# A change to a kernel

A Trainium2 kernel in Tile. Each change is traced through the code before it is run; then its result is given, and at the end why.

## The inputs

From the reference program:

~~~python
D_MODEL = 2048
BATCH = 1
SEQ = 512
DEPTH = 1
PLE_DIM = 256
ATTN_WIDTH = D_MODEL // 2
CONV_WIDTH = D_MODEL - ATTN_WIDTH
HEAD_DIM = 64
N_Q_HEADS = ATTN_WIDTH // HEAD_DIM
N_KV_HEADS = 4
GQA_GROUP = N_Q_HEADS // N_KV_HEADS
KV_WIDTH = N_KV_HEADS * HEAD_DIM
WINDOW = 128
BLOCK = 128
ROT_DIM = HEAD_DIM // 4
ROPE_THETA = 500000.0
CONV_K = 3
CONV_GROUPS = 16
EPS = 1e-6
NEG_INF = -1e30
SEG_WIDTHS = (ATTN_WIDTH, KV_WIDTH, KV_WIDTH, ATTN_WIDTH,
              CONV_WIDTH, CONV_WIDTH, CONV_WIDTH, CONV_WIDTH)
IN_WIDTH = sum(SEG_WIDTHS)
SPLITS = [int(v) for v in np.cumsum(SEG_WIDTHS)[:-1]]
kernel_name = "hymba_swa_sink_shortconv_ple"
_drawn_inputs = setup_inputs
def setup_inputs(seed: int = 0) -> dict:
    key = jax.random.key(seed)
    ks = jax.random.split(key, 16)
    f32 = jnp.float32
    nrm = lambda k, shape, scale: jax.random.normal(k, shape, f32) * scale
    return {
        "x": nrm(ks[0], (BATCH, SEQ, D_MODEL), 1.0),
        "p": nrm(ks[1], (DEPTH, BATCH, SEQ, PLE_DIM), 1.0),
        "norm_gain": 1.0 + nrm(ks[2], (DEPTH, D_MODEL), 0.02),
        "w_in": nrm(ks[3], (DEPTH, D_MODEL, IN_WIDTH), D_MODEL ** -0.5),
        "q_norm_gain": 1.0 + nrm(ks[4], (DEPTH, HEAD_DIM), 0.02),
        "k_norm_gain": 1.0 + nrm(ks[5], (DEPTH, HEAD_DIM), 0.02),
        "attn_sinks": nrm(ks[6], (DEPTH, N_Q_HEADS), 0.5),
        "conv_w": nrm(ks[7], (DEPTH, CONV_K, CONV_WIDTH), CONV_K ** -0.5),
        "w_out": nrm(ks[8], (DEPTH, D_MODEL, D_MODEL), D_MODEL ** -0.5),
        "ple_gate_norm_gain": 1.0 + nrm(ks[9], (DEPTH, D_MODEL), 0.02),
        "w_ple_gate": nrm(ks[10], (DEPTH, D_MODEL, D_MODEL), D_MODEL ** -0.5),
        "b_ple_gate": nrm(ks[11], (DEPTH, D_MODEL), 0.01),
        "w_ple_proj": nrm(ks[12], (DEPTH, PLE_DIM, D_MODEL), PLE_DIM ** -0.5),
        "ple_norm_gain": 1.0 + nrm(ks[13], (DEPTH, D_MODEL), 0.02),
    }
def setup_inputs(seed=0):
    import zlib
    import numpy as np
    out = dict(_drawn_inputs(seed))
    spreads = {}
    factors = {'norm_gain': 3.79,
     'q_norm_gain': 180.33,
     'k_norm_gain': 154.707,
     'attn_sinks': 200.0,
     'ple_gate_norm_gain': 200.0,
     'b_ple_gate': 200.0,
     'ple_norm_gain': 200.0}
    for name, (base, spread) in spreads.items():
        noise = np.random.default_rng([zlib.crc32(name.encode()), seed]).standard_normal(out[name].shape)
        drawn = base * np.exp(spread * noise) if base else spread * noise
        out[name] = __import__('jax').numpy.asarray(drawn.astype(out[name].dtype))
    for name, factor in factors.items():
        out[name] = (out[name] * factor).astype(out[name].dtype)
    return out
~~~

## The kernel

This version passes the check below. Parts that the changes do not touch are left out, as marked.

~~~python
from contextlib import ExitStack
import numpy as np
import concourse.bass as bass
import concourse.tile as tile
from concourse import mybir
from concourse._compat import with_exitstack
F32 = mybir.dt.float32
F32R = mybir.dt.float32r
AF = mybir.ActivationFunctionType
ALU = mybir.AluOpType
P = 128
T = 512
D = 2048
KT = D // P
NB = T // P
HD = 64
NH = 16
NKV = 4
ROT = 16
EPS = 1e-6
NEG = -1e30
TQ, TK, TV, TGA, TCB, TCC, TCH, TGC = 0, 8, 10, 12, 20, 28, 36, 44
NIN = 52
def f32(ap):
    return ap.bitcast(F32)
@with_exitstack
def hymba_layer(ctx: ExitStack, tc: tile.TileContext, io):
    nc = tc.nc
    PSUM = bass.MemoryType.PSUM
    ctx.enter_context(tc.manual_schedule(engines={mybir.EngineType.PE}))
    const = ctx.enter_context(tc.tile_pool(name="const", bufs=1))
    dram = ctx.enter_context(tc.tile_pool(name="dram", bufs=1, space=bass.MemoryType.DRAM))
    small = ctx.enter_context(tc.tile_pool(name="small", bufs=4))
    rowp = ctx.enter_context(tc.tile_pool(name="rowp", bufs=4))
    big = ctx.enter_context(tc.tile_pool(name="big", bufs=31))
    ps_t = ctx.enter_context(tc.tile_pool(name="ps_t", bufs=2, space=PSUM))
    wide = ctx.enter_context(ExitStack())
    wsp = wide.enter_context(tc.tile_pool(name="wsp", bufs=4, side="right"))
    wraw = wide.enter_context(tc.tile_pool(name="wraw", bufs=3, side="right"))
    hsp = wide.enter_context(tc.tile_pool(name="hsp", bufs=32, side="right"))
    ps_s = wide.enter_context(tc.tile_pool(name="ps_s", bufs=1, space=PSUM))
    ps_o = wide.enter_context(tc.tile_pool(name="ps_o", bufs=1, space=PSUM))
    ps_m = wide.enter_context(tc.tile_pool(name="ps_m", bufs=1, space=PSUM))
    ps_g_stack = ctx.enter_context(ExitStack())
    ps_g = ps_g_stack.enter_context(tc.tile_pool(name="ps_g", bufs=2, space=PSUM, side="right"))
    def cload(name, shape):
        t = const.tile(shape, F32, name=name)
        nc.gpsimd.dma_start(t, io[name])
        return t
    order = [TQ + i for i in range(8)]
# ... lines 51 to 53 left out
    E_AT = (0, 2, 4, 6)
# ... lines 55 to 62 left out
    RAW_AHEAD, SPLIT_AHEAD = 2, 3
    xt = []
    def load_x():
        xt.append(big.tile([P, T], F32, tag="big", name="x"))
        nc.sync.dma_start(xt[-1], io["x"][len(xt) - 1])
    def fetch(s):
        for j in range(min(s // 2 + RAW_AHEAD + 1, len(jobs))):
            if j not in raws:
                raws[j] = wraw.tile([P, 8, P], F32, name="raw")
                if j < 8:
                    for c in (slice(0, 4), slice(4, 8)):
                        load_x()
                        nc.sync.dma_start(raws[j][:, c], jobs[j][:, c])
                else:
                    nc.sync.dma_start(raws[j], jobs[j])
    def want(s, ahead):
        fetch(s)
        ahead = ahead if s > 5 else 0
        for j in range(min(s + ahead + 1, 2 * len(jobs))):
            if j not in splits:
                raw = raws[j // 2][:, (j % 2) * 4 : (j % 2) * 4 + 4]
                wh = wsp.tile([P, 4, P], F32R, name="wh")
                wl = wsp.tile([P, 4, P], F32R, name="wl")
                nc.scalar.copy(wh, raw)
                nc.vector.tensor_tensor(wl, raw, f32(wh), op=ALU.subtract)
                splits[j] = (wh, wl)
        return splits[s]
    def split_tile(src, scale=None, name="s", pool=None):
        pool, tag = (big, "big") if pool is None else (pool, "h")
        h = pool.tile([P, T], F32R, tag=tag, name=name + "h")
        l = pool.tile([P, T], F32R, tag=tag, name=name + "l")
        if scale is None:
            nc.scalar.copy(h, src)
            nc.vector.tensor_tensor(l, src, f32(h), op=ALU.subtract)
        else:
            nc.scalar.activation(h, src, AF.Copy, scale=scale)
            nc.vector.scalar_tensor_tensor(l, src, scale, f32(h), op0=ALU.mult, op1=ALU.subtract)
        return h, l
    later = []
    clock = [0]
    def at(when, fn):
        later.append((when, len(later), fn))
    def tick():
        clock[0] += 1
        for item in sorted(x for x in later if x[0] <= clock[0]):
            later.remove(item)
            item[2]()
    def flush():
        while later:
            tick()
    def mm3(ps, wh, wl, ah, al, first, last):
        nc.tensor.matmul(ps, wh, ah, start=first, stop=False)
        nc.tensor.matmul(ps, wh, al, start=False, stop=False)
        nc.tensor.matmul(ps, wl, ah, start=False, stop=last)
    job = [0]
    def next_job(ahead=SPLIT_AHEAD):
        job[0] += 1
        return want(job[0] - 1, ahead)
    def gemm_tile(acts, mid=None):
        ps = ps_g.tile([P, T], F32, name="psg")
        for k in range(KT):
            if k == KT // 2 and mid:
                mid()
            if k % 4 == 0:
                wh, wl = next_job()
            ah, al = acts[k]
            mm3(ps, wh[:, k % 4, :], wl[:, k % 4, :], ah, al, k == 0, k == KT - 1)
            if k % 2:
                tick()
        return ps
    const.tile([P, 8], F32, name="pad")
    half_neg = const.tile([P, 32], F32, name="half_neg")
    nc.vector.memset(half_neg, -0.5)
    zeros = big.tile([P, P], F32, tag="big", name="zeros")
    nc.vector.memset(zeros, 0.0)
    nc.scalar.activation(half_neg[:, 31:], zeros[:, :1], AF.Copy, bias=-0.5)
    warm_ps = ps_o.tile([P, P], F32, name="pso")
    for _ in range(10):
        nc.tensor.matmul(warm_ps, zeros, zeros, start=True, stop=True)
    ind = const.tile([P, 2 * P], F32R, name="ind")
    for c in range(2):
        nc.vector.tensor_copy(ind[:, c * P : (c + 1) * P], zeros)
    norm_g = const.tile([P, KT], F32, name="norm_gain")
    nc.sync.dma_start(norm_g, io["norm_gain"])
    ident = cload("ident", [P, P])
    gate_g = cload("ple_gate_norm_gain", [P, KT])
# ... lines 149 to 151 left out
    nsink = const.tile([P, NH], F32, name="nsink")
    def half_sums(pm, hl, t, first, last):
        w = ind[:, P - 2 * t : 2 * P - 2 * t]
        nc.tensor.matmul(pm, w, hl[0], start=first, stop=False)
        nc.tensor.matmul(pm, w, hl[1], start=False, stop=last)
    def take_rows(pm, rows):
        sb = big.tile([rows, T], F32, tag="big", name="rowsum")
        nc.scalar.copy(sb, pm[:rows])
        return sb
    def to_tokens(sb):
        rows = sb.shape[0]
        pt = ps_m.tile([P, T], F32, name="psm")
        out = pt[:, : NB * rows].rearrange("p (b r) -> p b r", r=rows)
        for b in range(NB):
            nc.tensor.transpose(out[:, b, :], sb[:, b * P : (b + 1) * P], ident[:rows, :rows])
        return out
    def rstd(ms, n, out):
        nc.vector.tensor_scalar(ms, ms, 1.0 / n, EPS, op0=ALU.mult, op1=ALU.add)
        width = int(np.prod(ms.shape[1:]))
        e = half_neg[:, :width]
        if len(ms.shape) == 3:
            e = e.rearrange("p (a b) -> p a b", a=ms.shape[1])
        nc.gpsimd.tensor_tensor(out, ms, e, op=ALU.pow)
    tok = {}
    def token_rstd(name, sq, out, when):
        def sums():
            pm = ps_o.tile([P, T], F32, name="pso")
            half_sums(pm, hl, 0, True, True)
            tok["s"] = take_rows(pm, 2)
        def turn():
            ms = small.tile([P, NB], F32, name="ms")
            nc.vector.tensor_reduce(ms, to_tokens(tok["s"]), axis=mybir.AxisListType.X, op=ALU.add)
            r = tok[name] = const.tile([P, NB], F32, name="r_" + name)
            rstd(ms, D, r)
            tok["rb"] = big.tile([P, NB, P], F32, tag="big", name="rb")
            nc.vector.tensor_copy(tok["rb"], r.unsqueeze(2).broadcast_to([P, NB, P]))
        def rows():
            pb = ps_m.tile([P, T], F32, name="psm")
            for b in range(NB):
                nc.tensor.transpose(pb[:, b * P : (b + 1) * P], tok["rb"][:, b, :], ident)
            nc.scalar.copy(out, pb)
# ... lines 193 to 195 left out
    acc = rowp.tile([P, T], F32, tag="rows", name="acc_x")
    hs = []
    head = ExitStack()
    head.enter_context(tc.manual_schedule(engines={mybir.EngineType.Activation, mybir.EngineType.DVE}))
    k_ps = ps_s.tile([P, 4, 2 * P], F32, name="pss").rearrange("p (t a) b -> p t (a b)", t=2)
    kv_ps = [k_ps[:, 0], k_ps[:, 1]] + [ps_t.tile([P, T], F32, name="pst") for _ in range(2)]
    for k in range(KT):
# ... lines 203 to 214 left out
        else:
            sq = big.tile([P, T], F32, tag="big", name="sq_x")
# ... lines 217 to 222 left out
    rx = rowp.tile([P, T], F32, tag="rows", name="rows_x")
    rx2 = rowp.tile([P, T], F32, tag="rows", name="rows_xx")
    rx2_tok = const.tile([P, NB], F32, name="rx2_tok")
    def x_squared():
        nc.vector.tensor_tensor(rx2_tok, tok["x"], tok["x"], op=ALU.mult)
        nc.vector.tensor_tensor(rx2, rx, rx, op=ALU.mult)
# ... lines 229 to 231 left out
    mixraw = [None] * 16
    with ExitStack() as att:
        tab = att.enter_context(tc.tile_pool(name="tab", bufs=1))
        ap = att.enter_context(tc.tile_pool(name="ap", bufs=2))
        cw = att.enter_context(tc.tile_pool(name="cw", bufs=2))
        mask = tab.tile([P, 2 * P], F32, name="mask")
        nc.gpsimd.dma_start(mask, io["mask"])
        cos = tab.tile([P, T], F32, name="cos")
        sin = tab.tile([P, T], F32, name="sin")
# ... lines 241 to 244 left out
        vv = tab.tile([P, NB, NKV, 2, HD], F32R, name="vv")
        nscale = tab.tile([P, NB, NH], F32, name="nscale")
        def squares(ps):
            sq = big.tile([P, T], F32, tag="big", name="sqh")
            nc.scalar.activation(sq, ps, AF.Square)
            return sq
        def head_scale(rows, out):
            shape = [P, NB, rows.shape[0]]
            ms = small.tile(shape, F32, name="msh")
            nc.vector.tensor_tensor(
                ms, to_tokens(rows), rx2_tok.unsqueeze(2).broadcast_to(shape), op=ALU.mult
            )
            rstd(ms, HD, ms)
            nc.vector.tensor_tensor(out, ms, tok["x"].unsqueeze(2).broadcast_to(shape), op=ALU.mult)
        def rotate(ps, g):
            t1 = big.tile([P, T], F32, tag="big", name="rot")
            sh = cw.tile([P, T], F32, tag="cw", name="shf", bufs=4)
            nc.vector.stream_shuffle(sh, ps, shuf)
            nc.vector.scalar_tensor_tensor(t1, ps, g[:, 0:1], cos, op0=ALU.mult, op1=ALU.mult)
            nc.vector.scalar_tensor_tensor(sh, sh, g[:, 1:2], sin, op0=ALU.mult, op1=ALU.mult)
            nc.vector.tensor_tensor(t1, t1, sh, op=ALU.add)
            return t1
# ... lines 267 to 269 left out
        rk = small.tile([P, NB, NKV], F32, name="rk")
        rbs = []
        def sum_k():
            pm = ps_o.tile([P, T], F32, name="pso")
            for t in range(2):
                half_sums(pm, sqs[t], t, t == 0, t == 1)
            tok["k"] = take_rows(pm, 4)
        def scale_k():
            head_scale(tok["k"], rk)
            for t in range(2):
                r = rk[:, :, 2 * t : 2 * t + 2]
                rbs.append(big.tile([P, NB, 2, HD], F32, tag="big", name="rkb"))
                nc.vector.tensor_copy(rbs[t], r.unsqueeze(3).broadcast_to([P, NB, 2, HD]))
        def finish_k(t):
            pb = ps_m.tile([P, T], F32, name="psm")
# ... lines 285 to 288 left out
            for hf in range(2):
                j = 2 * t + hf
                own, oth = slice(hf * HD, hf * HD + HD), slice((1 - hf) * HD, (1 - hf) * HD + HD)
                khh[j] = big.tile([P, T], F32R, tag="big", name="khh")
                kll[j] = big.tile([P, T], F32R, tag="big", name="kll")
# ... lines 294 to 301 left out
        for t in range(2):
            def scale_v(t=t):
                vt = tok["v", t] = big.tile([P, T], F32, tag="big", name="vt")
                nc.vector.tensor_tensor(vt, kv_ps[2 + t], rx, op=ALU.mult)
            def finish_v(t=t):
                vt = tok["v", t]
                pb = ps_m.tile([P, T], F32, name="psm")
                for b in range(NB):
                    nc.tensor.transpose(pb[:, b * P : (b + 1) * P], vt[:, b * P : (b + 1) * P], ident)
                src = pb.rearrange("p (b j d) -> p b j d", b=NB, j=2)
                hi, lo = vv[:, :, 2 * t : 2 * t + 2, 0, :], vv[:, :, 2 * t : 2 * t + 2, 1, :]
                nc.scalar.copy(hi, src)
                nc.vector.tensor_tensor(lo, src, f32(hi), op=ALU.subtract)
# ... lines 315 to 317 left out
        def q_tile(t):
            ps = gemm_tile(hs)
            sq = split_tile(squares(ps))
            def sum_q():
                if t % 4 == 0:
                    tok["q"] = ps_o.tile([P, T], F32, name="pso")
                half_sums(tok["q"], sq, t % 4, t % 4 == 0, t % 4 == 3)
                if t % 4 == 3:
                    tok["q"] = take_rows(tok["q"], 8)
            def scale_q():
                sl = nscale[:, :, 2 * t - 6 : 2 * t + 2]
                head_scale(tok["q"], sl)
                nc.vector.tensor_scalar(sl, sl, -(HD**-0.5), None, op0=ALU.mult)
# ... lines 331 to 334 left out
            for hf in range(2):
                own, oth = slice(hf * HD, hf * HD + HD), slice((1 - hf) * HD, (1 - hf) * HD + HD)
                st = big.tile([P, T], F32R, tag="big", name="qst")
# ... lines 338 to 340 left out
        def attention(j, n, when):
            lo = 0 if n else P
            cell = {}
            def scores():
                sc = ps_s.tile([P, 4, 2 * P], F32, name="pss")
# ... lines 346 to 350 left out
                t = ap.tile([P, 4, 2 * P], F32, name="prob")
                negm = small.tile([P, 4], F32, name="negm")
                sums = small.tile([P, 4], F32, name="sums")
                sk = small.tile([P, 4], F32, name="sk")
# ... lines 355 to 372 left out
            def turn():
                cell["pt"] = []
                for kt in range(lo // P, 2):
                    pt_ = ps_t.tile([P, T], F32, name="pst")
                    for r in range(4):
                        nc.tensor.transpose(
                            pt_[:, r * P : (r + 1) * P], cell["t"][:, r, kt * P : (kt + 1) * P], ident
                        )
                    h = ap.tile([P, T], F32R, name="pth_a", bufs=2)
                    l = ap.tile([P, T], F32R, name="ptl_a", bufs=2)
                    nc.scalar.copy(h, pt_)
                    nc.vector.tensor_tensor(l, pt_, f32(h), op=ALU.subtract)
                    cell["pt"].append((n - 1 + kt, h, l))
            def values():
                po = ps_o.tile([P, 4, P], F32, name="pso")
# ... lines 388 to 392 left out
                up = cw.tile([P, 4, P], F32, tag="cw", name="up", bufs=4)
                nc.scalar.copy(up[HD:], po[HD:])
                for r in range(4):
                    m = 2 * j + r // 2
                    if mixraw[m] is None:
                        mixraw[m] = big.tile([P, T], F32, tag="big", name="attn")
# ... lines 399 to 410 left out
        for i in range(8):
            ps = gemm_tile(hs)
            zc = cw.tile([P, T], F32, tag="cw", name="zc", bufs=4)
            nc.vector.tensor_tensor(zc, ps, rx2, op=ALU.mult)
            ps = gemm_tile(hs)
            u = cw.tile([P, T + 2], F32, tag="u", name="u", bufs=2)
            nc.gpsimd.memset(u[:, 0:2], 0.0)
            nc.vector.tensor_tensor(u[:, 2:], ps, zc, op=ALU.mult)
            y = big.tile([P, T], F32, tag="big", name="yconv")
            nc.vector.tensor_scalar(y, u[:, 0:T], convw[:, 0, i : i + 1], None, op0=ALU.mult)
            for s in (1, 2):
                nc.vector.scalar_tensor_tensor(
                    y, u[:, s : s + T], convw[:, s, i : i + 1], y, op0=ALU.mult, op1=ALU.add
                )
            ps = gemm_tile(hs)
            nc.vector.tensor_tensor(y, ps, y, op=ALU.mult)
            nc.vector.tensor_tensor(y, y, rx, op=ALU.mult)
            mixraw[8 + i] = y
        flush()
    fx = ctx.enter_context(tc.tile_pool(name="fx", bufs=21, reuse_waits="tile"))
    homes = {"big": big, "rows": rowp, "fx": fx}
    room = {"big": 0, "rows": 0, "fx": 0}
    tt, stt = nc.vector.tensor_tensor, nc.vector.scalar_tensor_tensor
    def slot(name, home=None):
        if home is None:
            home = max(room, key=room.get)
            assert room[home] > 0
            room[home] -= 1
        return home, homes[home].tile([P, 2, 2 * P], F32R, tag=home, name=name)
    def make_forms(raw, tmp, name, pick=lambda: None):
        out, g = {}, {}
        def one(key, src):
            s = slot(name, pick())
            h, l = s[1][:, 0], s[1][:, 1]
            nc.scalar.copy(h, src)
            tt(l, src, f32(h), op=ALU.subtract)
            out[key] = ([s[0]], h, l)
        def two(keys, src):
            hs_, ls_ = slot(name, pick()), slot(name, pick())
            h, l = (s[1].rearrange("p a b -> p (a b)") for s in (hs_, ls_))
            nc.scalar.copy(h, src)
            tt(l, src, f32(h), op=ALU.subtract)
            for i, key in enumerate(keys):
                half = slice(i * 2 * P, (i + 1) * 2 * P)
                out[key] = ([hs_[0], ls_[0]] if i else [], h[:, half], l[:, half])
        def block(i, j):
            return raw[j][:, i * 2 * P : (i + 1) * 2 * P]
        def g1():
            g["57"] = tmp()
            tt(g["57"][:, : 2 * P], block(1, 1), block(1, 0), op=ALU.subtract)
            one(1, block(0, 0))
        def g5():
            one(5, g["57"][:, : 2 * P])
        def g63():
            g["63"] = tmp()
            g6, g3 = g["63"][:, : 2 * P], g["63"][:, 2 * P :]
            stt(g6, block(0, 0), -1.0, g["57"][:, : 2 * P], op0=ALU.mult, op1=ALU.subtract)
            stt(g3, block(0, 1), -1.0, g6, op0=ALU.mult, op1=ALU.subtract)
        def f63():
            two((6, 3), g["63"])
        def g7():
            tt(g["57"][:, 2 * P :], block(0, 0), block(1, 0), op=ALU.subtract)
            one(7, g["57"][:, 2 * P :])
        def f24():
            two((2, 4), raw[1])
        return out, [g1, g5, g63, f63, g7, f24]
    def btile(name):
        return big.tile([P, T], F32, tag="big", name=name)
    pts = []
    for k in range(2):
        pt = btile("pt")
        nc.gpsimd.dma_start(pt, io["p"][k])
        pts.append(split_tile(pt, name="pts"))
    esq = const.tile([P, NB, 4], F32, name="esq")
    e_dram = [[dram.tile([P, 2, T], F32, name=f"e{t}{n}") for n in range(4)] for t in range(2)]
    def e_block(n):
        pg = btile("pg")
        nc.gpsimd.dma_start(pg, io["ple_norm_gain"][:, n * T : (n + 1) * T])
        ws = [next_job(ahead) for ahead in (2, 1)]
        for t in range(NB):
            ps = ps_t.tile([P, T], F32, name="pst")
            for k, (wh, wl) in enumerate(ws):
                wh, wl = (w.rearrange("p a b -> p (a b)") for w in (wh, wl))
                h, l = (a[:, t * P : (t + 1) * P] for a in pts[k])
                for i, (a, w) in enumerate(((h, wh), (l, wh), (h, wl))):
                    nc.tensor.matmul(ps, a, w, start=k == 0 and i == 0, stop=k == 1 and i == 2)
            e = btile("e")
            nc.scalar.activation(e, ps, AF.Square, accum_out=esq[:, t, n : n + 1])
            e = btile("e")
            tt(e, ps, pg, op=ALU.mult)
            nc.gpsimd.dma_start(e_dram[t // 2][n][:, t % 2], e)
    mixf = []
    def gate_rows(i, ps):
        s = btile("gate") if i < 13 else rowp.tile([P, T], F32, tag="rows", name="gate")
        tt(s, ps, rx, op=ALU.mult)
        nc.scalar.activation(s, s, AF.Silu)
        return s
    for i in range(16):
        ps = gemm_tile(hs, mid=(lambda i=i: e_block(E_AT.index(i))) if i in E_AT else None)
        if i == 15:
            break
        tt(mixraw[i], gate_rows(i, ps), mixraw[i], op=ALU.mult)
        if i % 2:
            home = "fx" if i < 6 else "big"
            tmp = btile if i < 12 else lambda name: rowp.tile([P, T], F32, tag="rows", name=name)
            out, work = make_forms(mixraw[i - 1 : i + 1], lambda: tmp("g"), "mix", lambda: home)
            for piece in work:
                piece()
            mixf.append(out)
    wide.close()
    def inv_rms(sq, name):
        ms = small.tile([P, NB], F32, name="ms")
        nc.vector.tensor_reduce(ms, sq, axis=mybir.AxisListType.X, op=ALU.add)
        r = const.tile([P, NB], F32, name="r_" + name)
        rstd(ms, D, r)
        return r
    r_e = inv_rms(esq, "e")
    ps_abc = [ctx.enter_context(tc.tile_pool(name=f"ps_{i}", bufs=1, space=PSUM, reuse_waits="tile")) for i in range(2)]
    quad = ctx.enter_context(tc.tile_pool(name="quad", bufs=4, side="right", reuse_waits="tile"))
    wx = ctx.enter_context(tc.tile_pool(name="wx", bufs=4, side="right", reuse_waits="tile"))
    wy = ctx.enter_context(tc.tile_pool(name="wy", bufs=4, side="right", reuse_waits="tile"))
    spl = ctx.enter_context(tc.tile_pool(name="spl", bufs=3, side="right", reuse_waits="tile"))
    ws_ = ctx.enter_context(tc.tile_pool(name="ws", bufs=2, side="right", reuse_waits="tile"))
    io_p = ctx.enter_context(tc.tile_pool(name="io_p", bufs=6, side="right", reuse_waits="tile"))
    E = mybir.EngineType
    ctx.enter_context(tc.manual_schedule(engines={E.PE, E.Activation, E.DVE, E.SP, E.Pool}))
    def itile(name):
        return io_p.tile([P, T], F32, tag="io", name=name)
    def qtile(name):
        return quad.tile([P, 2, T], F32, tag="q", name=name)
    groups = [(io["w_out"], 0), (io["w_out"], 1), (io["w_ple_gate"], 0), (io["w_ple_gate"], 1)]
    chunks = [(0, 1, 2, 3), (0, 1, 2, 3), (0, 1, 3, 2), (0, 1, 3, 2)]
    T1_BY_DMA = {(1, c) for c in range(4)} | {(2, c) for c in (0, 1, 3)}
    steps = []
    for g in range(4):
        c0, c1, c2, c3 = chunks[g]
        if g in (0, 3):
            order = [(f, c) for c in chunks[g] for f in (1, 5)]
        elif g == 1:
            order = [(f, c) for f in (1, 5) for c in chunks[g]]
        else:
            order = [(f, c) for f in (1, 5) for c in (c0, c1, c2)] + [(1, c3), (5, c3)]
        order += [(f, c) for c in chunks[g] for f in (6, 3)]
        order += [(7, c) for c in chunks[g]]
        order += [(f, c) for c in chunks[g] for f in (2, 4)]
        steps += [(g, f, c) for f, c in order]
    steps[-3], steps[-2] = steps[-2], steps[-3]
    at_step = {s: i for i, s in enumerate(steps)}
    PER = len(steps) // 4
    loads = {wx: [], wy: [], ws_: []}
    for g in range(4):
        w, n = groups[g]
        by = sorted(chunks[g], key=lambda c: at_step[g, 1, c])
        loads[wx] += [((g, "x", c), w[n, 0, 0, c], at_step[g, 1, c], at_step[g, 4, c]) for c in by]
        loads[wy] += [((g, "y", c), w[n, 0, 1, c], at_step[g, 5, c], at_step[g, 7, c]) for c in by]
        for r, f0, f in ((1, 6, 3), (0, 2, 4)):
            loads[ws_] += [((g, "s", r, c), w[n, 1, r, c], at_step[g, f0, c], at_step[g, f, c]) for c in chunks[g]]
    got, weights = {}, []
    held = {pool: [] for pool in loads}
    SLOTS = {wx: 4, wy: 4, ws_: 2}
    def load_more():
        while True:
            ready = [
                (loads[p][0][2], i) for i, p in enumerate(loads)
                if loads[p] and (len(held[p]) < SLOTS[p] or held[p][-SLOTS[p]] < len(weights))
            ]
            if not ready:
                return
            pool = list(loads)[min(ready)[1]]
            key, src, _, last = loads[pool].pop(0)
            held[pool].append(last)
            t = got[key] = pool.tile([P, 2, T], F32, tag="w", name="w" + key[1])
            nc.sync.dma_start(t, src)
    def add_block(t, g, r, c):
        w, n = groups[g]
        nc.gpsimd.dma_start(t, w[n, r, 1, c], accum_op=ALU.add)
    def prepare(upto):
        while len(weights) <= min(upto, len(steps) - 1):
            load_more()
            g, f, c = steps[len(weights)]
            x = got[g, "x", c]
            if f == 5 and (g, c) not in T1_BY_DMA:
                tt(x, x, got[g, "y", c], op=ALU.add)
            if f in (6, 4):
                tt(x, x, got[g, "s", 1 if f == 6 else 0, c], op=ALU.add)
            src = {3: lambda: got[g, "s", 1, c], 2: lambda: got[g, "s", 0, c], 7: lambda: got[g, "y", c]}.get(f, lambda: x)()
            wl = spl.tile([P, 2, T], F32R, name="wl")
            wh = spl.tile([P, 2, T], F32R, name="wh")
            nc.scalar.copy(wh, src)
            tt(wl, src, f32(wh), op=ALU.subtract)
            weights.append((wh, wl))
            if f == 1 and (g, c) in T1_BY_DMA:
                add_block(x, g, 0, c)
        load_more()
    before, after = {}, {}
    def soon(table, s, fn, *args):
        table.setdefault(s, []).append((fn, args))
    def forms_at(target, j, raw, name, when, tmp=None, pick=lambda: None):
        target[j], work = make_forms(raw, tmp or (lambda: itile("g")), name, pick)
        for s, piece in zip(when, work):
            soon(after, s, piece)
    psum = {}
    def run_step(s, forms):
        g, f, c = steps[s]
        for fn, args in before.pop(s, ()):
            fn(*args)
        prepare(s + 2)
        acc = {1: "a", 6: "a", 7: "a", 4: "a", 5: "b", 3: "b", 2: "c"}[f]
        start = f in (1, 5, 2)
        mine = [x for x in steps if x[:2] == (g, f)]
        first, last = c == mine[0][2], c == mine[-1][2]
        if start and first:
            psum[g, acc] = ps_abc[("abc".index(acc) + g) % 3].tile([P, 2, T], F32, name="psp")
        ps = psum[g, acc]
        wh, wl = weights[s]
        def products(t, f=f, c=c, wh=wh, wl=wl, first=first, last=last):
            for i in range(2):
                _, h, l = forms[2 * c + i][f]
                h, l = (a[:, t * P : (t + 1) * P] for a in (h, l))
                for n, (a, w) in enumerate(((h, wh), (l, wh), (h, wl))):
                    nc.tensor.matmul(
                        ps[:, t], a, w[:, i], start=start and first and i == 0 and n == 0,
                        stop=last and i == 1 and n == 2, skip_group_check=not start,
                    )
        if s == len(steps) - 2:
            tail_products.append(products)
            products(0)
        elif s == len(steps) - 1:
            products(0)
            tail_products[0](1)
            products(1)
        else:
            for t in range(2):
                products(t)
        if g % 2:
            for i in range(2):
                for home in forms[2 * c + i][f][0]:
                    room[home] += 1
        while s in after:
            for fn, args in after.pop(s):
                fn(*args)
    tail_products = []
    x2_dram = [[dram.tile([P, 2, T], F32, name=f"x2{t}{n}") for n in range(4)] for t in range(2)]
    x2sq = const.tile([P, NB, 4], F32, name="x2sq")
    tokens = io["x_tok"].rearrange("b p n -> p b n")
    def part(ap, t, n):
        return ap[:, 2 * t : 2 * t + 2, n * T : (n + 1) * T]
    x2q = {}
    def out_group(g):
        s0 = g * PER
        def new(t, n):
            x2q[t, 2 * g + n] = qtile("x2")
            return x2q[t, 2 * g + n]
        def take(t, n, acc, sign):
            nc.scalar.activation(new(t, n), psum[g, acc], AF.Copy, scale=sign)
        def join(t, n, acc, op):
            q = x2q[t, 2 * g + n]
            tt(q, q, psum[g, acc], op=op)
        def add_x(t, n):
            nc.gpsimd.dma_start(x2q[t, 2 * g + n], part(tokens, t, 2 * g + n), accum_op=ALU.add)
        def load_x(t, n):
            nc.sync.dma_start(new(t, n), part(tokens, t, 2 * g + n))
        def done(t, n):
            x = x2q[t, 2 * g + n]
            for b in range(2):
                nc.scalar.activation(
                    itile("junk"), x[:, b], AF.Square, accum_out=x2sq[:, 2 * t + b, 2 * g + n : 2 * g + n + 1]
                )
            nc.gpsimd.dma_start(x2_dram[t][2 * g + n], x)
        a1 = max(at_step[g, 1, c] for c in range(4))
        soon(before, a1 + 1, take, 0, 0, "a", 1.0)
        soon(after, a1 + 1, add_x, 0, 0)
        soon(before, s0 + 8, take, 1, 1, "b", -1.0)
        soon(after, s0 + 8, add_x, 1, 1)
        soon(before, s0 + 15, take, 0, 1, "a", -1.0)
        soon(after, s0 + 16, join, 0, 1, "b", ALU.subtract)
        soon(after, s0 + 17, add_x, 0, 1)
        soon(after, s0 + 18, load_x, 1, 0)
        soon(before, s0 + 20, join, 1, 1, "a", ALU.subtract)
        soon(after, s0 + 20, done, 1, 1)
        soon(after, s0 + 22, done, 0, 1)
        soon(after, s0 + 27, join, 0, 0, "c", ALU.add)
        soon(after, s0 + 28, join, 1, 0, "a", ALU.add)
        soon(after, s0 + 28, done, 0, 0)
        soon(after, s0 + 29, done, 1, 0)
    gatef, turned = {}, {}
    def reload(t, n):
        x2q[t, n] = qtile("x2")
        nc.sync.dma_start(x2q[t, n], x2_dram[t][n])
    def turn(j, t):
        src = x2q[t, j // 2]
        pt = ps_t.tile([P, 2, 2, P], F32, name="pst")
        for i in range(2):
            for b in range(2):
                f = (2 * j + i) % 4
                nc.tensor.transpose(pt[:, i, b], src[:, b, f * P : (f + 1) * P], ident)
        if j not in turned:
            turned[j] = [itile("x2t") for _ in range(2)]
        for i in range(2):
            nc.scalar.activation(
                turned[j][i][:, t * 2 * P : (t + 1) * 2 * P], pt[:, i].rearrange("p b t -> p (b t)"),
                AF.Copy, scale=gate_g[:, 2 * j + i : 2 * j + i + 1],
            )
    def x2_forms(j, when):
        forms_at(gatef, j, turned[j], "x2s", when)
    s1, s2 = PER, 2 * PER
    for j, when, start in (
        (0, (4, 5), (5, 6, 6, 7, 8, 9)),
        (1, (7, 8), (9, 10, 10, 11, 12, 13)),
        (2, (12, 14), (14, 15, 16, 16, 17, 17)),
        (3, (13, 15), (18, 18, 18, 19, 19, 20)),
        (6, (23, 21), (24, 24, 25, 25, 26, 26)),
        (7, (24, 22), (27, 27, 28, 28, 29, 29)),
        (4, (30, 30), (31, 31, 31, 32, 32, 32)),
        (5, (31, 32), (33, 33, 33, 34, 34, 34)),
    ):
        for t in range(2):
            soon(after, s1 + when[t], turn, j, t)
        soon(after, s1 + max(when), x2_forms, j, [s1 + s for s in start])
    soon(after, s1 + 9, reload, 0, 1)
    soon(after, s1 + 10, reload, 1, 1)
    r_2, n_2 = [], []
    def token_scale():
        r_2.append(inv_rms(x2sq, "x2"))
        n_2.append(const.tile([P, NB], F32, name="nr_x2"))
        nc.vector.tensor_scalar(n_2[0], r_2[0], -1.0, None, op0=ALU.mult)
    soon(after, s2 + 3, token_scale)
    out = io["out"].rearrange("b p n -> p b n")
    def gate_group(g):
        s0 = g * PER
        q, ext = {}, {}
        def column(r, t, b):
            return r[:, 2 * t + b : 2 * t + b + 1]
        def load_b():
            ext["b"] = itile("gb")
            nc.sync.dma_start(ext["b"], io["b_ple_gate"][2 * (g - 2)][:, 0])
        def take(t, n, acc, r):
            q[t, n] = qtile("z")
            for b in range(2):
                nc.scalar.activation(q[t, n][:, b], psum[g, acc][:, b], AF.Copy, scale=column(r[0], t, b))
        def add_b(t, n):
            nc.gpsimd.dma_start(q[t, n], io["b_ple_gate"][2 * (g - 2) + n], accum_op=ALU.add)
        def join(t, n, acc, r):
            z = q[t, n]
            for b in range(2):
                stt(z[:, b], psum[g, acc][:, b], column(r[0], t, b), z[:, b], op0=ALU.mult, op1=ALU.add)
        def whole(t, n, b, cols=slice(0, T)):
            stt(
                q[t, n][:, b, cols], psum[g, "a"][:, b, cols], column(r_2[0], t, b), ext["b"][:, cols],
                op0=ALU.mult, op1=ALU.add,
            )
        def load_e(t, n):
            ext[t, n] = [itile("e") for _ in range(2)]
            for b in range(2):
                nc.sync.dma_start(ext[t, n][b], e_dram[t][2 * (g - 2) + n][:, b])
        def sigmoid(t, n):
            nc.scalar.activation(q[t, n], q[t, n], AF.Sigmoid)
        def times_e(t, n, b, cols=slice(0, T)):
            z = q[t, n]
            stt(z[:, b, cols], z[:, b, cols], column(r_e, t, b), ext[t, n][b][:, cols], op0=ALU.mult, op1=ALU.mult)
        def add_x2(t, n):
            nc.gpsimd.dma_start(q[t, n], x2_dram[t][2 * (g - 2) + n], accum_op=ALU.add)
        def store(t, n):
            nc.gpsimd.dma_start(part(out, t, 2 * (g - 2) + n), q[t, n])
        def finish(t, n, s):
            soon(after, s, sigmoid, t, n)
            for b in range(2):
                soon(after, s + 1, times_e, t, n, b)
            soon(after, s + 1, add_x2, t, n)
            soon(after, s + 5, store, t, n)
        a1 = max(at_step[g, 1, c] for c in range(4))
        soon(before, a1 + 1, take, 0, 0, "a", r_2)
        soon(after, a1 + 2, add_b, 0, 0)
        soon(before, s0 + 8, take, 1, 1, "b", n_2)
        soon(after, s0 + 9, add_b, 1, 1)
        soon(before, s0 + 15, take, 0, 1, "a", n_2)
        soon(after, s0 + 15, load_e, 1, 1)
        soon(after, s0 + 16, join, 0, 1, "b", n_2)
        soon(after, s0 + 17, add_b, 0, 1)
        soon(after, s0 + 17, load_e, 0, 1)
        soon(before, s0 + 20, join, 1, 1, "a", n_2)
        finish(1, 1, s0 + 20)
        finish(0, 1, s0 + 21)
        soon(after, s0 + 22, load_b)
        soon(after, s0 + 23, load_e, 0, 0)
        def new_z():
            q[1, 0] = qtile("z")
        if g == 2:
            soon(after, s0 + 25, load_e, 1, 0)
            soon(after, s0 + 27, join, 0, 0, "c", r_2)
            soon(after, s0 + 28, new_z)
            for b in range(2):
                soon(after, s0 + 28, whole, 1, 0, b)
            finish(0, 0, s0 + 28)
            finish(1, 0, s0 + 29)
            return
        def spare(name):
            home = max(room, key=room.get)
            room[home] -= 1
            return homes[home].tile([P, T], F32, tag=home, name=name)
        def load_x2(t, n):
            ext["x2", t, n] = [spare("xb") for _ in range(2)]
            for b in range(2):
                nc.sync.dma_start(ext["x2", t, n][b], x2_dram[t][2 + n][:, b])
        def piece(t, n, b, cols=slice(0, T)):
            z = q[t, n][:, b, cols]
            nc.scalar.activation(z, z, AF.Sigmoid)
            times_e(t, n, b, cols)
            tt(z, z, ext["x2", t, n][b][:, cols], op=ALU.add)
            nc.sync.dma_start(part(out, t, 2 + n)[:, b, cols], z)
        def tail():
            for b in range(2):
                for h in range(2):
                    c = slice(h * 2 * P, (h + 1) * 2 * P)
                    whole(1, 0, b, c)
                    piece(1, 0, b, c)
        soon(after, s0 + 21, load_x2, 0, 0)
        soon(after, s0 + 22, load_x2, 1, 0)
        soon(after, s0 + 24, load_e, 1, 0)
        soon(after, s0 + 25, join, 0, 0, "c", r_2)
        for b in range(2):
            soon(after, s0 + 26, piece, 0, 0, b)
        soon(after, s0 + 27, new_z)
        soon(after, s0 + 27, tail)
    for g in range(4):
        for i, c in enumerate(chunks[g]):
            soon(after, g * PER + 8 + i, lambda g=g, c=c: add_block(got[g, "y", c], g, 1, c))
    out_group(0)
    out_group(1)
    gate_group(2)
# ... lines 841 to 844 left out
    ps_abc.append(ctx.enter_context(tc.tile_pool(name="ps_2", bufs=1, space=PSUM, side="right", reuse_waits="tile")))
    last_mix = itile("mix")
    tt(last_mix, s, mixraw[15], op=ALU.mult)
    mixraw[15] = last_mix
    picks = iter(["big", "rows", "rows", "rows", "rows", "big", "big"])
    forms7 = {}
    forms_at(forms7, 7, mixraw[14:16], "mix", (0, 1, 2, 3, 4, 5), pick=lambda: next(picks))
    mixf.append(forms7[7])
    for s in range(len(steps)):
        run_step(s, mixf if s < s2 else gatef)
    while after:
        for fn, args in after.pop(min(after)):
            fn(*args)
def _layout(inputs):
    a = {k: np.asarray(v) for k, v in inputs.items()}
    def ktiles(w):
        k, n = w.shape
        w = w.reshape(2, k // 256, P, n // P, P).transpose(3, 0, 2, 1, 4)
        return np.ascontiguousarray(w).reshape(n // P, 2, P, k // 256, P)
    def blocks(w):
        w = w.reshape(4, 2, 2, P, D // 1024, 2, 512).transpose(4, 2, 5, 0, 3, 1, 6)
        return np.ascontiguousarray(w)
    def cols(v):
        return np.ascontiguousarray(v.reshape(-1, P).T)
    half = ROT // 2
    partner = np.arange(HD)
    partner[:half], partner[half:ROT] = np.arange(half, ROT), np.arange(half)
    inv = np.power(500000.0, -np.arange(half) * 2.0 / ROT).astype(np.float32)
    ang = (np.arange(T, dtype=np.float32)[None, :] * inv[:, None]).astype(np.float64)
    cos, sin = np.ones((HD, T)), np.zeros((HD, T))
    cos[:half], cos[half:ROT] = np.cos(ang), np.cos(ang)
# ... lines 876 to 880 left out
    return {
# ... lines 882 to 892 left out
        "ple_norm_gain": np.tile(a["ple_norm_gain"][0], (P, 1)),
        "q_norm_gain": np.stack([np.tile(a["q_norm_gain"][0], 2), np.tile(a["q_norm_gain"][0][partner], 2)], 1),
        "k_norm_gain": np.stack([np.tile(a["k_norm_gain"][0], 2), np.tile(a["k_norm_gain"][0][partner], 2)], 1),
        "attn_sinks": np.tile(a["attn_sinks"], (P, 1)),
        "conv_w": np.ascontiguousarray(a["conv_w"][0].reshape(3, 8, P).transpose(2, 0, 1)),
        "cos": np.tile(cos, (2, 1)).astype(np.float32),
        "sin": np.tile(sin, (2, 1)).astype(np.float32),
# ... lines 900 to 902 left out
def build(arrays):
    import concourse.bacc as bacc
    nc = bacc.Bacc("TRN2", target_bir_lowering=False, num_devices=1)
    io = {
        n: nc.dram_tensor(f"in_{n}", v.shape, mybir.dt.from_np(v.dtype), kind="ExternalInput").ap()
        for n, v in arrays.items()
    }
    io["out"] = nc.dram_tensor("out_t", (NB, P, D), F32, kind="ExternalOutput").ap()
    with tile.TileContext(nc) as tc:
        hymba_layer(tc, io)
    return nc
def kernel(**inputs):
    from concourse.bass_utils import run_bass_kernel_spmd
    arrays = _layout(inputs)
    nc = build(arrays)
    r = run_bass_kernel_spmd(nc, [{f"in_{n}": v for n, v in arrays.items()}], core_ids=[0])
    return r.results[0]["out_t"].reshape(1, T, D)
~~~

## The check

Each version is built for the chip and then run in the instruction-level simulator with its race detector on. The run must end, and the outputs must be finite and agree with the reference within bounds. A version can fail by a data race, a semaphore race, a deadlock, NaN or inf, wrong values, a read of memory that it has not written, or a refusal by the build. The simulator fills memory that was never written with NaN and refuses most reads of bytes that still belong to an earlier tile. Tile gives a tile its slot at its first write; tiles of one tag take their slots in the order in which the code first writes them, while other ready work may be reordered; a deadlock over slots is found when the kernel is built.

## Change 1, to the kernel above

~~~diff
--- before.py
+++ after.py
@@ -437,7 +437,7 @@
             assert room[home] > 0
             room[home] -= 1
         return home, homes[home].tile([P, 2, 2 * P], F32R, tag=home, name=name)
-    def make_forms(raw, tmp, name, pick=lambda: None):
+    def make_forms(raw, tmp, name, pick=lambda: None, drop=lambda tile: None, move=None):
         out, g = {}, {}
         def one(key, src):
             s = slot(name, pick())
@@ -468,11 +468,21 @@
             stt(g3, block(0, 1), -1.0, g6, op0=ALU.mult, op1=ALU.subtract)
         def f63():
             two((6, 3), g["63"])
+            drop(g["63"])
         def g7():
             tt(g["57"][:, 2 * P :], block(0, 0), block(1, 0), op=ALU.subtract)
             one(7, g["57"][:, 2 * P :])
+            drop(g["57"])
+            drop(raw[0])
         def f24():
-            two((2, 4), raw[1])
+            src = raw[1]
+            if move is not None:
+                src = move("g")
+                nc.scalar.copy(src, raw[1])
+                drop(raw[1])
+            two((2, 4), src)
+            if move is None:
+                drop(raw[1])
         return out, [g1, g5, g63, f63, g7, f24]
     def btile(name):
         return big.tile([P, T], F32, tag="big", name=name)
@@ -530,8 +540,8 @@
     wx = ctx.enter_context(tc.tile_pool(name="wx", bufs=4, side="right", reuse_waits="tile"))
     wy = ctx.enter_context(tc.tile_pool(name="wy", bufs=4, side="right", reuse_waits="tile"))
     spl = ctx.enter_context(tc.tile_pool(name="spl", bufs=3, side="right", reuse_waits="tile"))
-    ws_ = ctx.enter_context(tc.tile_pool(name="ws", bufs=2, side="right", reuse_waits="tile"))
-    io_p = ctx.enter_context(tc.tile_pool(name="io_p", bufs=6, side="right", reuse_waits="tile"))
+    ws_ = ctx.enter_context(tc.tile_pool(name="ws", bufs=3, side="right", reuse_waits="tile"))
+    io_p = ctx.enter_context(tc.tile_pool(name="io_p", bufs=4, side="right", reuse_waits="tile"))
     E = mybir.EngineType
     ctx.enter_context(tc.manual_schedule(engines={E.PE, E.Activation, E.DVE, E.SP, E.Pool}))
     def itile(name):
@@ -544,9 +554,7 @@
     steps = []
     for g in range(4):
         c0, c1, c2, c3 = chunks[g]
-        if g in (0, 3):
-            order = [(f, c) for c in chunks[g] for f in (1, 5)]
-        elif g == 1:
+        if g != 2:
             order = [(f, c) for f in (1, 5) for c in chunks[g]]
         else:
             order = [(f, c) for f in (1, 5) for c in (c0, c1, c2)] + [(1, c3), (5, c3)]
@@ -567,7 +575,7 @@
             loads[ws_] += [((g, "s", r, c), w[n, 1, r, c], at_step[g, f0, c], at_step[g, f, c]) for c in chunks[g]]
     got, weights = {}, []
     held = {pool: [] for pool in loads}
-    SLOTS = {wx: 4, wy: 4, ws_: 2}
+    SLOTS = {wx: 4, wy: 4, ws_: 3}
     def load_more():
         while True:
             ready = [
@@ -584,15 +592,24 @@
     def add_block(t, g, r, c):
         w, n = groups[g]
         nc.gpsimd.dma_start(t, w[n, r, 1, c], accum_op=ALU.add)
+    summed = [0]
+    def sums(upto):
+        while summed[0] <= min(upto, len(steps) - 1):
+            g, f, c = steps[summed[0]]
+            before_it = {5: 1, 6: 5, 4: 6}.get(f)
+            if before_it and at_step[g, before_it, c] >= len(weights):
+                return
+            load_more()
+            if before_it and (f, g, c) not in [(5, *x) for x in T1_BY_DMA]:
+                x = got[g, "x", c]
+                tt(x, x, got[(g, "y", c) if f == 5 else (g, "s", 1 if f == 6 else 0, c)], op=ALU.add)
+            summed[0] += 1
     def prepare(upto):
         while len(weights) <= min(upto, len(steps) - 1):
             load_more()
+            sums(len(weights))
             g, f, c = steps[len(weights)]
             x = got[g, "x", c]
-            if f == 5 and (g, c) not in T1_BY_DMA:
-                tt(x, x, got[g, "y", c], op=ALU.add)
-            if f in (6, 4):
-                tt(x, x, got[g, "s", 1 if f == 6 else 0, c], op=ALU.add)
             src = {3: lambda: got[g, "s", 1, c], 2: lambda: got[g, "s", 0, c], 7: lambda: got[g, "y", c]}.get(f, lambda: x)()
             wl = spl.tile([P, 2, T], F32R, name="wl")
             wh = spl.tile([P, 2, T], F32R, name="wh")
@@ -605,15 +622,12 @@
     before, after = {}, {}
     def soon(table, s, fn, *args):
         table.setdefault(s, []).append((fn, args))
-    def forms_at(target, j, raw, name, when, tmp=None, pick=lambda: None):
-        target[j], work = make_forms(raw, tmp or (lambda: itile("g")), name, pick)
-        for s, piece in zip(when, work):
-            soon(after, s, piece)
     psum = {}
     def run_step(s, forms):
         g, f, c = steps[s]
         for fn, args in before.pop(s, ()):
             fn(*args)
+        sums(s + 4)
         prepare(s + 2)
         acc = {1: "a", 6: "a", 7: "a", 4: "a", 5: "b", 3: "b", 2: "c"}[f]
         start = f in (1, 5, 2)
@@ -697,43 +711,53 @@
     def reload(t, n):
         x2q[t, n] = qtile("x2")
         nc.sync.dma_start(x2q[t, n], x2_dram[t][n])
-    def turn(j, t):
-        src = x2q[t, j // 2]
-        pt = ps_t.tile([P, 2, 2, P], F32, name="pst")
+    homes_of = {}
+    def spare(name):
+        home = max(room, key=room.get)
+        assert room[home] > 0
+        room[home] -= 1
+        t = homes[home].tile([P, T], F32, tag=home, name=name)
+        homes_of[id(t)] = home, t
+        return t
+    def let_go(t):
+        room[homes_of.pop(id(t))[0]] += 1
+    def turn(j, tile, drop, move):
+        raw = [tile("x2t") for _ in range(2)]
         for i in range(2):
-            for b in range(2):
-                f = (2 * j + i) % 4
-                nc.tensor.transpose(pt[:, i, b], src[:, b, f * P : (f + 1) * P], ident)
-        if j not in turned:
-            turned[j] = [itile("x2t") for _ in range(2)]
-        for i in range(2):
+            pt = ps_t.tile([P, 4, P], F32, name="pst")
+            f = (2 * j + i) % 4
+            for b in range(4):
+                nc.tensor.transpose(pt[:, b], x2q[b // 2, j // 2][:, b % 2, f * P : (f + 1) * P], ident)
             nc.scalar.activation(
-                turned[j][i][:, t * 2 * P : (t + 1) * 2 * P], pt[:, i].rearrange("p b t -> p (b t)"),
-                AF.Copy, scale=gate_g[:, 2 * j + i : 2 * j + i + 1],
+                raw[i], pt.rearrange("p b t -> p (b t)"), AF.Copy, scale=gate_g[:, 2 * j + i : 2 * j + i + 1]
             )
-    def x2_forms(j, when):
-        forms_at(gatef, j, turned[j], "x2s", when)
+        gatef[j], work = make_forms(raw, lambda: tile("g"), "x2s", drop=drop, move=move)
+        turned[j] = dict(zip(("1", "5", "g63", "63", "7", "24"), work))
+    def pieces(j, names):
+        for n in names.split():
+            turned[j].pop(n)()
     s1, s2 = PER, 2 * PER
-    for j, when, start in (
-        (0, (4, 5), (5, 6, 6, 7, 8, 9)),
-        (1, (7, 8), (9, 10, 10, 11, 12, 13)),
-        (2, (12, 14), (14, 15, 16, 16, 17, 17)),
-        (3, (13, 15), (18, 18, 18, 19, 19, 20)),
-        (6, (23, 21), (24, 24, 25, 25, 26, 26)),
-        (7, (24, 22), (27, 27, 28, 28, 29, 29)),
-        (4, (30, 30), (31, 31, 31, 32, 32, 32)),
-        (5, (31, 32), (33, 33, 33, 34, 34, 34)),
+    for j, when, plan in (
+        (0, 3, {4: "1 5", 5: "g63 63", 6: "7", 7: "24"}),
+        (1, 7, {8: "1 5", 9: "g63", 10: "63 7", 11: "24"}),
+        (2, 11, {12: "1 5", 13: "g63 63", 14: "7 24"}),
+        (3, 14, {15: "1 5", 16: "g63 63", 17: "7", 18: "24"}),
+        (6, 22, {23: "1 5", 32: "g63", 33: "63", 36: "7", 44: "24"}),
+        (7, 23, {24: "1 5", 34: "g63", 35: "63", 41: "7", 45: "24"}),
+        (4, 29, {30: "1 5", 37: "g63", 38: "63", 42: "7", 46: "24"}),
+        (5, 30, {31: "1 5", 39: "g63", 40: "63", 43: "7", 47: "24"}),
     ):
-        for t in range(2):
-            soon(after, s1 + when[t], turn, j, t)
-        soon(after, s1 + max(when), x2_forms, j, [s1 + s for s in start])
-    soon(after, s1 + 9, reload, 0, 1)
-    soon(after, s1 + 10, reload, 1, 1)
+        where = (spare, let_go, itile if j == 5 else None) if j >= 4 else (itile, lambda t: None, None)
+        soon(after, s1 + when, turn, j, *where)
+        for s, names in plan.items():
+            soon(after, s1 + s, pieces, j, names)
+    for t in range(2):
+        soon(after, s1 + 8 + t, reload, t, 1)
     r_2, n_2 = [], []
     def token_scale():
         r_2.append(inv_rms(x2sq, "x2"))
         n_2.append(const.tile([P, NB], F32, name="nr_x2"))
-        nc.vector.tensor_scalar(n_2[0], r_2[0], -1.0, None, op0=ALU.mult)
+        nc.gpsimd.tensor_scalar(n_2[0], r_2[0], -1.0, None, op0=ALU.mult)
     soon(after, s2 + 3, token_scale)
     out = io["out"].rearrange("b p n -> p b n")
     def gate_group(g):
@@ -759,8 +783,8 @@
                 q[t, n][:, b, cols], psum[g, "a"][:, b, cols], column(r_2[0], t, b), ext["b"][:, cols],
                 op0=ALU.mult, op1=ALU.add,
             )
-        def load_e(t, n):
-            ext[t, n] = [itile("e") for _ in range(2)]
+        def load_e(t, n, tile=itile):
+            ext[t, n] = [tile("e") for _ in range(2)]
             for b in range(2):
                 nc.sync.dma_start(ext[t, n][b], e_dram[t][2 * (g - 2) + n][:, b])
         def sigmoid(t, n):
@@ -792,22 +816,18 @@
         finish(1, 1, s0 + 20)
         finish(0, 1, s0 + 21)
         soon(after, s0 + 22, load_b)
-        soon(after, s0 + 23, load_e, 0, 0)
+        soon(after, s0 + 23, load_e, 0, 0, itile if g == 2 else spare)
         def new_z():
             q[1, 0] = qtile("z")
         if g == 2:
-            soon(after, s0 + 25, load_e, 1, 0)
             soon(after, s0 + 27, join, 0, 0, "c", r_2)
             soon(after, s0 + 28, new_z)
             for b in range(2):
                 soon(after, s0 + 28, whole, 1, 0, b)
             finish(0, 0, s0 + 28)
-            finish(1, 0, s0 + 29)
+            soon(after, s0 + 29, load_e, 1, 0)
+            finish(1, 0, s0 + 31)
             return
-        def spare(name):
-            home = max(room, key=room.get)
-            room[home] -= 1
-            return homes[home].tile([P, T], F32, tag=home, name=name)
         def load_x2(t, n):
             ext["x2", t, n] = [spare("xb") for _ in range(2)]
             for b in range(2):
@@ -819,14 +839,16 @@
             tt(z, z, ext["x2", t, n][b][:, cols], op=ALU.add)
             nc.sync.dma_start(part(out, t, 2 + n)[:, b, cols], z)
         def tail():
-            for b in range(2):
-                for h in range(2):
-                    c = slice(h * 2 * P, (h + 1) * 2 * P)
+            z = q[1, 0]
+            for b, parts in ((0, 1), (1, 2)):
+                cols = [slice(h * T // parts, (h + 1) * T // parts) for h in range(parts)]
+                for c in cols:
                     whole(1, 0, b, c)
+                for c in cols:
                     piece(1, 0, b, c)
         soon(after, s0 + 21, load_x2, 0, 0)
         soon(after, s0 + 22, load_x2, 1, 0)
-        soon(after, s0 + 24, load_e, 1, 0)
+        soon(after, s0 + 24, load_e, 1, 0, spare)
         soon(after, s0 + 25, join, 0, 0, "c", r_2)
         for b in range(2):
             soon(after, s0 + 26, piece, 0, 0, b)
@@ -834,7 +856,7 @@
         soon(after, s0 + 27, tail)
     for g in range(4):
         for i, c in enumerate(chunks[g]):
-            soon(after, g * PER + 8 + i, lambda g=g, c=c: add_block(got[g, "y", c], g, 1, c))
+            soon(after, g * PER + 6 + 2 * i, lambda g=g, c=c: add_block(got[g, "y", c], g, 1, c))
     out_group(0)
     out_group(1)
     gate_group(2)
@@ -847,9 +869,10 @@
     tt(last_mix, s, mixraw[15], op=ALU.mult)
     mixraw[15] = last_mix
     picks = iter(["big", "rows", "rows", "rows", "rows", "big", "big"])
-    forms7 = {}
-    forms_at(forms7, 7, mixraw[14:16], "mix", (0, 1, 2, 3, 4, 5), pick=lambda: next(picks))
-    mixf.append(forms7[7])
+    out7, work = make_forms(mixraw[14:16], lambda: itile("g"), "mix", lambda: next(picks))
+    mixf.append(out7)
+    for i, piece in enumerate(work):
+        soon(after, i, piece)
     for s in range(len(steps)):
         run_step(s, mixf if s < s2 else gatef)
     while after:
~~~

### Trace

1. Hunks in order.
- `make_forms`: gains `drop` and `move`; g63, g57 and `raw[0]` are dropped, and `raw[1]` may first be copied to `move("g")`.
- Pools: `ws` goes from 2 to 3 bufs, `io_p` from 6 to 4.
- `steps`: groups 0 and 3 use the order of group 1.
- `SLOTS[ws_]` is 3.
- New `sums`: it takes the DVE additions into x out of `prepare` and is called with `s + 4`.
- `forms_at` is removed.
- `turn` does both halves at once; `pieces`, `spare` and `let_go` are new. j = 4..7 draw scratch from big/rows/fx, and j = 5 also uses `move=itile`. Reloads come one step earlier.
- `n_2` is computed on GpSimd.
- `load_e` takes a tile maker. Group 2's last quarter comes later; group 3 uses `spare`.
- `tail` is reshaped; `add_block` on y moves to `6 + 2 * i`; forms7 is scheduled inline.

2. Space. A `ws` tile `[P, 2, T]` F32 is 4 KiB per partition and an `io` tile 2 KiB. One more `ws` buffer adds 4096 bytes and two fewer `io` buffers remove 4096. The total is unchanged.

3. Step numbers. Each group has 8 (f 1, 5) + 8 (f 6, 3) + 4 (f 7) + 8 (f 2, 4) = 28 steps, so `PER` = 28, s1 = 28, s2 = 56 and group 3 starts at 84. Inside a group f3 falls on 9, 11, 13, 15, f7 on 16..19 and f4 on 21, 23, 25, 27. Group 3's swap puts f4 on 26 and 27 at its end.

4. Can `sums` alter x before an older form of it has been split? The guard `at_step[g, before_it, c] >= len(weights)` returns until the earlier split is emitted. In group 2, (5, c3) at 7 follows (1, c3) at 6: the early call returns, and `sums(len(weights))` inside `prepare` completes it with `len(weights)` = 7. The `T1_BY_DMA` pairs skip only the f5 addition, as before.

5. Does `got` hold the `s` tile when `sums` looks four steps ahead? At the call, `len(weights)` is s + 2, which is k - 2 for step k = s + 4. An `s` load needs the load three places back to have its last step below that. For f6 at k that last step is k - 5, and for f4 it is k - 6. In the swapped tail, s0 for c3 follows the load for c0, last used at 21. No missing key.

6. `add_block` on y runs after steps 6, 8, 10, 12. The f5 sums that read the old y are emitted by `prepare(s + 2)` no later than step 5. The f7 splits that need the new y are for 16..19, prepared at 14..17. Both sides keep their order.

7. PSUM: with a1 = 3, `take(0, 0, "a")` stands before step 4, and accumulator a is next written by f6 at 8, so it holds exactly the f1 sum. Group g's b reuses the pool of group g - 1's c, read after its step 27 or earlier; f5 starting at 4 is later than before. The two `ps_t` uses per `turn` are `[P, 4, P]`, one 2 KiB bank each.

8. Quad slots. B1 (x2 0,2) comes before s1+4, when the group 0 tiles stored after 20 and 22 are free. The reloads after s1+8 and s1+9 follow the turn of j = 1 after s1+7. B3 before s1+15 follows the turn of j = 3 after s1+14. In group 3, D1 before s2+32 and D2 before s2+36 find the slots stored at s2+25 and s2+26. The four slots suffice.

9. The `room` counter. Group 1 frees 16 by s1+7, 32 by s1+15, 40 by s1+19 and 56 by s1+27. Use: 28 after j = 3 at s1+18; 48 after s1+31, with the scratch of j = 4..7. At s1+40 use is 54 and `two` needs 2: it reaches 56, then g63 is dropped. At s1+41 it reaches 56 again and falls to 54. After s1+46 it is 55, so j = 5's "24" has only one free slot. That is why `move` copies `raw[1]` away and drops it before `two`. The assertion never fires. Each `drop` follows the last emitted reader: `g7` reads `raw[0]` and g57 after g63 is made.

10. `io` slots in group 1. A trip of j = 0 holds two raws, g57 and g63, four tiles; its "24" at s1+7 is registered before the turn of j = 1 at s1+7. j = 1, 2, 3 end at 11, 14 and 18 in the same manner, before the junk tiles of `done` at s1+20. Four slots carry this.

11. `io` slots in group 2, where the moved copy also draws one. `soon(after, s0 + 15, load_e, 1, 1)` makes two `itile("e")` after s2+15, and `soon(after, s0 + 17, load_e, 0, 1)` two more after s2+17. Their only readers are in `times_e`: `finish(1, 1, s0 + 20)` puts it after s2+21, and `finish(0, 1, s0 + 21)` after s2+22. From s2+17 to s2+21 all four slots belong to e tiles that still have readers ahead.

12. Does an `itile` fall in that interval? For j = 5 the plan has `47: "24"`, and s1 + 47 = 75 = s2 + 19. There `src = move("g")` is an `itile`, the fifth live one, first written by `nc.scalar.copy(src, raw[1])`. Could it come before the second pair of e tiles? No: tiles of one tag are first written in code order, and 17 precedes 19. With six slots it would have been the fifth of six; with `bufs=4` it must wait for an e tile.

13. What would release one? The DVE `times_e` of (1, 1), after s2+21, which reads z after `sigmoid`, an ACT instruction after s2+20. Activation is in `manual_schedule`, so the sigmoid stays behind the copy of step s2+19. The copy waits for `times_e`, `times_e` for the sigmoid, and the sigmoid for the copy. DVE also meets `tt(l, src, f32(h), ...)` of the same `f24` before `times_e`, closing a second ring. No other engine releases these tiles.

14. Remaining places. Group 2's `load_b` (22), `load_e(0, 0)` (23) and `load_e(1, 0)` (29, registered after the `times_e` of (0, 0)) would fit in four. Group 3's `spare` tiles need room, and its frees by step 23 exceed the eight taken. GpSimd's `tensor_scalar` on `n_2` touches only SBUF, so the rule that GpSimd has no PSUM access is kept. `tail` covers the whole row for b = 0 and two halves for b = 1; its local `z` is unused.

15. Weighing. Sums, quad slots, PSUM and the room count hold. The fifth `io` tile at s2+19 closes a cycle on every schedule that keeps ACT order, and a slot cycle is found when the kernel is built, before any value is computed. The forecast is a deadlock on the `io` tag between j = 5's moved copy and the four e tiles.

Verdict before the run: it deadlocks (chance of passing: 4 in 100).

### Result

The version deadlocked.

~~~text
DeadlockException: Deadlock detected!
Tile g_7536 (needed by I-7537, InstTensorCopy from kernel.py::481) is waiting for a slot of tag 'io' of pool 'io_p' (bufs=4); all of that tag's slots are held by e_7439, e_7440, e_7491, e_7492.
Tile wx_7567 (needed by I-7568, InstDMACopy from kernel.py::591) is waiting for a slot of tag 'w' of pool 'wx' (bufs=4); all of that tag's slots are held by wx_6869, wx_6925, wx_6991, wx_7522.
If the tiles on a line above must be live at the same time, raise bufs= for their tag or give some of them another tag.
  line 940, in kernel: nc = build(arrays)
  line 934, in build: with tile.TileContext(nc) as tc:
~~~

## Trying a fix

Steps 11 to 13 found it: g_7536 is the moved copy of j = 5, and e_7439, e_7440, e_7491 and e_7492 are the two pairs from `load_e`. The second pair must be first written after that copy; its readers come only after s2+22.

~~~diff
--- before.py
+++ after.py
@@ -812,5 +812,5 @@
         soon(after, s0 + 16, join, 0, 1, "b", n_2)
         soon(after, s0 + 17, add_b, 0, 1)
-        soon(after, s0 + 17, load_e, 0, 1)
+        soon(after, s0 + 20, load_e, 0, 1)
         soon(before, s0 + 20, join, 1, 1, "a", n_2)
         finish(1, 1, s0 + 20)
~~~

At s2+19 only the (1, 1) pair is live, so the moved copy is third. The (0, 1) pair takes the fourth slot and the copy's slot, whose readers are already queued, and still precedes `times_e` after s2+22. Group 3 has no competing `itile` there. The `wx` wait should end as the engines advance. Risks are a room or slot fault later in groups 2 and 3, hidden by this deadlock; the room count peaks at exactly 56. Chance of passing: 84 in 100.

The patched version passed the check.

The run confirms that a first write of the (0, 1) pair after the copy ends the deadlock, and that the check finds no later fault; the patched version was not run on a chip. The patch cures the fault and gives up three steps of load lead, in group 3 too, whose call of `gate_group` must stand among the lines left out and where nothing needed it. "must be first written after that copy" is too strong: the copy itself could be placed after a release. A room fault could not have been hidden by this deadlock either: `assert room[home] > 0` runs while the code is traced, and the message comes from line 934, where the scheduling is done on leaving the `with` block.

## Why change 1 failed

A fifth live tile of a four-slot tag waits for a release. The wait can never end if every release it could take depends on a later instruction of an engine that keeps code order and is itself waiting for that slot. The rule comes from the message and the code: `manual_schedule` includes Activation, which has both the copy and the `sigmoid` calls. Before the change `io_p` had six slots, and no moved copy was drawn.

On a chip. The build stops while the instructions are being ordered, so no program exists and nothing reaches a chip.

The trace in hindsight. The forecast was right. Steps 11 to 13 decided it.

Step 1 calls `spare` new, but `gate_group` already had one for group 3; the change moves it out and adds the assertion and the record in `homes_of`.

Step 7 is false in two phrases. "with a1 = 3" holds for groups 0, 1 and 3, counted inside the group, but in group 2 the last f1 is step 6. "f5 starting at 4 is later than before" holds for groups 0 and 3 only: group 1 already began f5 at 4, and group 2 still begins it at 3.

Step 4 names the wrong call: for group 2's (5, c3), `sums(s + 4)` returns at steps 3 and 4 and itself completes the addition at step 5, where `len(weights)`, counted inside the group, is already 7; `sums(len(weights))` inside `prepare` does not do it.

Step 5's k - 5 and k - 6 hold only for the last chunk of a group; for the other chunks the load three places back ends earlier, so its conclusion stands. Step 6 likewise credits `prepare(s + 2)` with the f5 sums, which `sums(s + 4)` emits, though its bound of step 5 holds.

The patched version passed with the parts that steps 4 to 10 and 14 judged left as they were, apart from the later load in groups 2 and 3.

To carry over. When a pool loses buffers or a new tile of its tag is drawn, list the tiles of that tag live at that step. If the new one finds no free slot, check whether every release it could take waits, directly or through other engines, for an instruction that stands behind the new tile's first write on an engine that keeps code order.
